# A change to a kernel

A Trainium2 kernel in raw Bass. Each change is traced through the code before it is run; then its result is given, and at the end why.

## The inputs

From the reference program:

~~~python
D_MODEL = 1024
BATCH = 1
SEQ = 512
DEPTH = 2
GRID_W = 64
CTX_LEN = 256
ROPE_THETA = 10000.0
Q_BLOCK = 128
EPS = 1e-6
CHUNK = 128
A_GROUPS = 4
A_GROUP_DIM = D_MODEL // 8
D_A = A_GROUPS * A_GROUP_DIM
B_HEADS = 8
B_KV_HEADS = 2
B_HEAD_DIM = 128
EV_A_END = 2 * D_A
EV_Q_END = EV_A_END + B_HEADS * B_HEAD_DIM
EV_K_END = EV_Q_END + B_KV_HEADS * B_HEAD_DIM
EV_IN = EV_K_END + B_KV_HEADS * B_HEAD_DIM
EV_OUT = D_A + B_HEADS * B_HEAD_DIM
D_C = D_MODEL // 2
CONV_W = 31
MLA_HEADS = 8
MLA_NOPE = 128
MLA_ROPE = 64
MLA_V = 128
Q_LORA = D_MODEL // 2
KV_LORA = D_MODEL // 4
OD_C_END = 2 * D_C
OD_Q_END = OD_C_END + Q_LORA
OD_IN = OD_Q_END + KV_LORA + MLA_ROPE
OD_OUT = D_C + MLA_HEADS * MLA_V
D_FF = 2816
FFN_CONV_W = 3
kernel_name = "hybrid_gmlp_gqa_conformer_mla_convffn_dit"
_drawn_inputs = setup_inputs
def setup_inputs(seed: int = 0) -> dict:
    key = jax.random.key(seed)
    ks = iter(jax.random.split(key, 40))
    ne, no = (DEPTH + 1) // 2, DEPTH // 2
    def nrm(shape, scale):
        return jax.random.normal(next(ks), shape, jnp.float32) * scale
    def gain(shape):
        return 1.0 + nrm(shape, 0.05)
    return dict(
        x=nrm((BATCH, SEQ, D_MODEL), 1.0),
        c=nrm((BATCH, D_MODEL), 1.0),
        ctx=nrm((BATCH, CTX_LEN, D_MODEL), 1.0),
        c_ctx=nrm((D_MODEL,), 1.0),
        mod_w=nrm((DEPTH, D_MODEL, 6 * D_MODEL), 0.5 * D_MODEL ** -0.5),
        mod_b=nrm((DEPTH, 6 * D_MODEL), 0.02),
        norm_g=gain((DEPTH, 4, D_MODEL)),
        ffn_w_in=nrm((DEPTH, D_MODEL, 2 * D_FF), D_MODEL ** -0.5),
        ffn_conv_w=nrm((DEPTH, FFN_CONV_W, D_FF), FFN_CONV_W ** -0.5),
        ffn_conv_b=nrm((DEPTH, D_FF), 0.02),
        ffn_w_out=nrm((DEPTH, D_FF, D_MODEL), D_FF ** -0.5),
        ev_w_in=nrm((ne, D_MODEL, EV_IN), D_MODEL ** -0.5),
        ev_a_ln=jnp.stack([gain((ne, D_A)), nrm((ne, D_A), 0.02)], axis=1),
        ev_w_s=nrm((ne, A_GROUPS, CHUNK, CHUNK), CHUNK ** -0.5),
        ev_b_s=1.0 + nrm((ne, A_GROUPS, CHUNK), 0.1),
        ev_qk_g=gain((ne, 2, B_HEAD_DIM)),
        ev_w_out=nrm((ne, EV_OUT, D_MODEL), EV_OUT ** -0.5),
        od_w_in=nrm((no, D_MODEL, OD_IN), D_MODEL ** -0.5),
        od_conv_w=nrm((no, CONV_W, D_C), CONV_W ** -0.5),
        od_conv_b=nrm((no, D_C), 0.02),
        od_c_ln=jnp.stack([gain((no, D_C)), nrm((no, D_C), 0.02)], axis=1),
        od_g_cq=gain((no, Q_LORA)),
        od_g_ckv=gain((no, KV_LORA)),
        od_w_uq=nrm((no, Q_LORA, MLA_HEADS * (MLA_NOPE + MLA_ROPE)), Q_LORA ** -0.5),
        od_w_ukv=nrm((no, KV_LORA, MLA_HEADS * (MLA_NOPE + MLA_V)), KV_LORA ** -0.5),
        od_w_out=nrm((no, OD_OUT, D_MODEL), OD_OUT ** -0.5),
    )
def setup_inputs(seed=0):
    import zlib
    import numpy as np
    out = dict(_drawn_inputs(seed))
    spreads = {}
    factors = {'ffn_conv_b': 7.616,
     'ev_b_s': 2.799,
     'ev_qk_g': 8.0,
     'od_conv_b': 56.976,
     'od_g_cq': 8.0,
     'od_g_ckv': 6.766,
     'od_conv_w': 3.437,
     'od_c_ln': 4.201}
    for name, (base, spread) in spreads.items():
        noise = np.random.default_rng([zlib.crc32(name.encode()), seed]).standard_normal(out[name].shape)
        drawn = base * np.exp(spread * noise) if base else spread * noise
        out[name] = jnp.asarray(drawn.astype(out[name].dtype))
    for name, factor in factors.items():
        out[name] = (out[name] * factor).astype(out[name].dtype)
    return out
~~~

## The kernel

This version passes the check below. Parts that the changes do not touch are left out, as marked.

~~~python
from contextlib import ExitStack
import numpy as np
import concourse.bass as bass
from concourse import mybir
P = 128
F32 = mybir.dt.float32
F32R = mybir.dt.float32r
ALU = mybir.AluOpType
ACT = mybir.ActivationFunctionType
AX_X = mybir.AxisListType.X
D = 1024
KD = D // P
LAT, CTX = 512, 256
TOK = LAT + CTX
LT, NT = LAT // P, TOK // P
FF = 2816
JF = FF // P
HEADS = 8
SLOT = 2048
EPS = 1e-6
KIB = 1024
N_EVZ, N_OUT, N_FF1, N_FF2, N_ODZ, N_UQ, N_UKV = 10, 6, JF, 12, 8, 3, 2
N_MOD0 = 8
EV0 = N_MOD0
EVO0 = EV0 + N_EVZ
F10 = EVO0 + N_OUT
F20 = F10 + N_FF1
OD0 = F20 + N_FF2
UQ0 = OD0 + N_ODZ
UKV0 = UQ0 + N_UQ
ODO0 = UKV0 + N_UKV
F11 = ODO0 + N_OUT
F21 = F11 + N_FF1
NSLOT = F21 + N_FF2
MODG = 6 * D // 512
# ... lines 36 to 38 left out
def build(nc, x, ctx, cvec, wpack, modw, modb, normg, ffcw, rope_ev, rope_od, qkg, aln, wsT, bs,
          odcw, odcln, gcq, gckv, out):
    es = ExitStack()
    with es:
        base = [16 * KIB + 128]
        uid = [0]
        def at(name, off, shape, dt=F32):
            return nc.alloc_sbuf_tensor_at(name, shape, dt, offset=base[0] + off)
        def sem(name):
            return es.enter_context(nc.semaphore(name))
        R_X, R_HT, R_A = 0, 24 * KIB, 72 * KIB
        R_RAW, R_WH, R_WL, R_MOD, R_GM, R_C = (138 * KIB, 154 * KIB, 170 * KIB, 186 * KIB, 194 * KIB, 202 * KIB)
        X = at("X", R_X, [P, NT, D])
        HTh = at("HTh", R_HT, [P, KD, TOK], F32R)
        HTl = at("HTl", R_HT + 24 * KIB, [P, KD, TOK], F32R)
        w_raw = [at(f"w_raw{i}", R_RAW + i * 8 * KIB, [P, SLOT]) for i in range(2)]
        w_hi = [at(f"w_hi{i}", R_WH + i * 8 * KIB, [P, SLOT], F32R) for i in range(2)]
        w_lo = [at(f"w_lo{i}", R_WL + i * 8 * KIB, [P, SLOT], F32R) for i in range(2)]
# ... lines 57 to 60 left out
        gmB = at("gmB", R_GM, [P, 2, D])
# ... lines 62 to 75 left out
        cw = const("cw", [P, 2, JF, 4])
# ... lines 77 to 82 left out
        ssq = const("ssq", [P, 64])
        rstd = const("rstd", [P, 64])
# ... lines 85 to 88 left out
        rmax = const("rmax", [P, 2])
        rsum = const("rsum", [P, 2])
        xn = at("xn", R_A, [P, NT, D])
        pre_tmp = [at(f"pre_tmp{i}", R_A + (24 + 3 * i) * KIB, [P, TOK]) for i in range(2)]
        junk = at("junk", R_A + 32 * KIB, [P, D])
        mod_raw = [at(f"mod_raw{i}", R_HT + 8 * i * KIB if i < 6 else R_A + (40 + 8 * (i - 6)) * KIB, [P, SLOT])
                   for i in range(N_MOD0)]
        A_ff = at("A_ff", R_A, [P, JF, TOK])
        A_ff_lat = at("A_ff_lat", R_A, [P, JF, LAT])
        cat_ev = at("cat_ev", R_A, [P, 12, TOK])
        cat_od = at("cat_od", R_A, [P, 12, LAT])
        a_hi = [at(f"a_hi{i}", R_HT + 3 * i * KIB, [P, TOK], F32R) for i in range(2)]
# ... lines 101 to 106 stand in the diff
        V32 = at("V32", R_A + 24 * KIB, [P, NT, 256])
        sA = at("sA", R_A + 30 * KIB, [P, 512])
        sB = at("sB", R_A + 32 * KIB, [P, 512])
        csn = at("csn", R_A + 34 * KIB, [P, 2, LT, 64])
        Zq = at("Zq", R_A + 36 * KIB, [P, NT, D])
        Kt = at("Kt", R_A + 60 * KIB, [P, NT, 256])
        qkgb = at("qkgb", R_GM, [P, 2, P])
        bsb = at("bsb", R_GM + 2 * KIB, [P, 512])
        alnb = at("alnb", R_A + 30 * KIB, [P, 2, 512])
        ws_sb = at("ws_sb", R_GM + 4 * KIB, [P, 512])
        KT = at("KT", R_HT, [P, 2, TOK])
        Vev = at("Vev", R_HT + 6 * KIB, [P, NT, 256])
        PTe = [at(f"PTe{i}", R_HT + (12 + 3 * i) * KIB, [P, TOK]) for i in range(2)]
        Pe = [at(f"Pe{i}", R_HT + (24 + 3 * i) * KIB, [P, TOK]) for i in range(3)]
        qTe = [at(f"qTe{i}", R_HT + (36 + i) * KIB, [P, P]) for i in range(2)]
        sptmp = [at(f"sptmp{i}", R_HT + (40 + 2 * i) * KIB, [P, 4, P]) for i in range(2)]
# ... lines 123 to 133 left out
        QTn = at("QTn", R_HT, [P, HEADS, LAT])
        QRT = at("QRT", R_HT + 16 * KIB, [P, 4, LAT])
        KTn = at("KTn", R_HT + 24 * KIB, [P, HEADS, TOK])
# ... lines 137 to 152 left out
        PS = es.enter_context(nc.psum_tensor("PS", [P, 8, 512], F32))
# ... lines 154 to 169 left out
        NORMS = {"pre0": NT, "pre1": NT, "pre2": NT, "pre3": LT}
        OUTS = {"evo": (12, NT), "ffo0": (JF, NT), "odo": (12, LT), "ffo1": (JF, LT)}
        def adds(stage, what):
            if stage in NORMS:
                return {"tr": KD, "hi": KD, "aff": KD, "lo_odd": KD // 2, "lo_even": KD // 2}.get(what, NORMS[stage])
            kt, tiles = OUTS[stage]
            return {"diag": len(gate_chunks(tiles)), "row": len(gate_chunks(tiles)),
                    "a_hi": 2 * kt, "a_lo": 2 * kt, "a_used": 2 * kt, "acc": 2 * tiles, "ssq": 2 * tiles,
# ... lines 178 to 180 left out
        def S(stage, what):
            name = {id(NORMS): "pre", id(OUTS): "out"}.get(id(family(stage)), stage)
            if (name, what) not in sems:
                sems[(name, what)] = sem(f"{name}_{what}")
            return sems[(name, what)]
        def since(stage, what):
            stages = family(stage)
            return sum(adds(other, what) for other in list(stages)[:list(stages).index(stage)])
# ... lines 189 to 199 left out
        def round_hi(act, n, i=None):
            r, more = n % 2, (0 if i is None else i)
# ... lines 202 to 207 left out
            nc.scalar.activation(w_hi[r][:, :], raw_slot(n)[:, :], ACT.Copy).then_inc(wh_ready, 1)
        def take_lo(dve, n, i=None):
            r, more = n % 2, (0 if i is None else i)
            dve.wait_ge(wh_ready, more * 2 + (n + 1))
            nc.vector.tensor_tensor(w_lo[r][:, :], raw_slot(n)[:, :], w_hi[r][:, :].bitcast(F32),
                                    ALU.subtract).then_inc(wl_ready, 1)
        def weights(pe, n, i=None):
            pe.wait_ge(wl_ready, (0 if i is None else i) * 2 + (n + 1))
# ... lines 216 to 224 left out
        def feature_slot(ns, n, tok, between=lambda step: None, pair=2):
            b, r = 3 * (ns % 2), n % 2
            last = None
            for mt in range(pair):
                for k in range(KD):
                    cols = slice(k * 256 + mt * P, k * 256 + mt * P + P)
# ... lines 231 to 236 left out
                    last = split_mm(outs, w_hi[r][:, cols], w_lo[r][:, cols], xs, k == 0, k == KD - 1)
            return last
        def token_slot(ns, n, tiles, width, between=lambda step: None):
            b, r = 3 * (ns % 2), n % 2
            last = None
            for t in range(tiles):
                o = PS[:, b + t // 2, (t % 2) * 256:(t % 2) * 256 + width]
                for k in range(KD):
                    between(t * KD + k)
                    wc = slice(k * 256, k * 256 + width)
                    xh, xl = HTh[:, k, t * P:(t + 1) * P], HTl[:, k, t * P:(t + 1) * P]
                    nc.tensor.matmul(o, xh, w_hi[r][:, wc], start=k == 0, stop=False)
                    nc.tensor.matmul(o, xh, w_lo[r][:, wc], start=False, stop=False)
                    last = nc.tensor.matmul(o, xl, w_hi[r][:, wc], start=False, stop=k == KD - 1)
# ... lines 251 to 253 left out
        def w_load(sp, n, i=None):
            r, more = n % 2, (0 if i is None else i)
            if n >= N_MOD0 + 2:
                sp.wait_ge(wl_ready, more * 2 + (n - 1))
            src = wpack[n] if i is None else wpack[bass.ds(i * 2 + n, 1)].rearrange("a p c -> (a p) c")
            sp.dma_start(w_raw[r][:, :], src).then_inc(landed[r], 16)
        def m_load(sp, q, i=None, step=0):
            r, more = q % 2, (0 if i is None else i)
            if q >= 2:
                sp.wait_ge(m_used, more * step + (q - 1))
            src = modw[q] if i is None else modw[bass.ds(i * step + q, 1)].rearrange("a p c -> (a p) c")
            sp.dma_start(m_raw[r][:, :], src).then_inc(m_landed[r], 16)
        def m_round(act, q, i=None):
            r, more = q % 2, (0 if i is None else i)
# ... lines 268 to 270 left out
            nc.scalar.activation(m_hi[r][:, :], m_raw[r][:, :], ACT.Copy).then_inc(m_hi_ready, 1)
        def m_split(dve, q, i=None):
            r, more = q % 2, (0 if i is None else i)
# ... lines 274 to 276 left out
        def m_product(pe, q, i=None):
            r, k, more = q % 2, q % KD, (0 if i is None else i)
# ... lines 279 to 284 left out
        def m_turn(pe, g, i=None):
            more = 0 if i is None else i
# ... lines 287 to 295 left out
        def m_rows(dve, g, i=None, bank=MODBANK):
            more = 0 if i is None else i
# ... lines 298 to 304 left out
        def m_columns(dve, g, i=None):
            more = 0 if i is None else i
            dve.wait_ge(m_sel_ready, more + (g + 1))
            layer, c0 = g // MODG, 4 * (g % MODG)
            cs = slice(c0, c0 + 4) if i is None else bass.ds(i * 4 + c0, 4)
            nc.vector.tensor_tensor(modc[:, layer, cs, :], PS[:, SELBANK, 0:8].rearrange("p (m s) -> p m s", s=2),
                                    modb_sb[:, layer, cs].unsqueeze(2).to_broadcast([P, 4, 2]), ALU.add).then_inc(m_evac, 1)
# ... lines 312 to 314 left out
        def power(pool, st, col, done="rstd", count=1):
            pool.wait_ge(S(st, "mean"), count)
            nc.gpsimd.tensor_tensor(col, col, halfneg[:, 0:col.shape[1]], ALU.pow).then_inc(S(st, done), 1)
        def prenorm_gain(dve, layer, which):
            o = 3 * which
            nc.vector.scalar_tensor_tensor(
                out=prescale[:, :, :], in0=modc[:, layer, (o + 1) * KD:(o + 2) * KD, :], scalar=1.0,
                in1=ng[:, layer, 2 * which, :].unsqueeze(2).to_broadcast([P, KD, 2]), op0=ALU.add, op1=ALU.mult)
        def pre_mean(dve, st, t):
            dve.wait_ge(S(st, "ssq"), since(st, "ssq") + t + 1)
            nc.vector.tensor_scalar(rstd[:, 8 + t:9 + t], ssq[:, 16 + t:17 + t], 1.0 / D, EPS, ALU.mult, ALU.add)\
                .then_inc(S(st, "mean"), 1)
        def pre_xn(dve, st, t):
            dve.wait_ge(S(st, "rstd"), since(st, "rstd") + t + 1)
            nc.vector.tensor_scalar(xn[:, t, :], X[:, t, :], rstd[:, 8 + t:9 + t], None, ALU.mult)\
                .then_inc(S(st, "xn"), 1)
        def prenorm_dve(dve, st, layer, which, tiles):
            o, w = 3 * which, tiles * P
            for k in range(KD):
                dve.wait_ge(S(st, "tr"), since(st, "tr") + k + 1)
                if k >= 2:
                    dve.wait_ge(S(st, "hi"), since(st, "hi") + k - 1)
                    if k % 2:
                        dve.wait_ge(S(st, "lo_odd"), since(st, "lo_odd") + k // 2)
                tmp = pre_tmp[k % 2]
                for s, (a, b) in enumerate(((0, LAT), (LAT, w))[:1 + (w > LAT)]):
                    last = nc.vector.tensor_scalar(tmp[:, a:b], pre_bank(k, s)[:, 0:b - a], prescale[:, k, s:s + 1],
                                                   modc[:, layer, o * KD + k, s:s + 1], ALU.mult, ALU.add)
                last.then_inc(S(st, "aff"), 1)
                if k % 2 == 1:
                    j = k - 1
                    dve.wait_ge(S(st, "hi"), since(st, "hi") + k)
                    nc.vector.tensor_tensor(HTl[:, j, 0:w], pre_tmp[0][:, 0:w], HTh[:, j, 0:w].bitcast(F32),
                                            ALU.subtract).then_inc(S(st, "lo_even"), 1)
                    dve.wait_ge(S(st, "lo_even"), since(st, "lo_even") + k // 2 + 1)
        def prenorm_pool(pool, st, tiles):
            w = tiles * P
            for t in range(tiles):
                pool.wait_ge(S(st, "mean"), since(st, "mean") + t + 1)
                nc.gpsimd.tensor_tensor(rstd[:, 8 + t:9 + t], rstd[:, 8 + t:9 + t], halfneg[:, 0:1], ALU.pow)\
                    .then_inc(S(st, "rstd"), 1)
            for k in range(1, KD, 2):
# ... lines 357 to 373 stand in the diff
            for k in range(KD):
                act.wait_ge(S(st, "aff"), since(st, "aff") + k + 1)
                nc.scalar.activation(HTh[:, k, 0:w], pre_tmp[k % 2][:, 0:w], ACT.Copy).then_inc(S(st, "hi"), 1)
        def pre_transposes(pe, st, k, tiles):
            if k == 0:
                pe.wait_ge(S(st, "xn"), since(st, "xn") + tiles)
            if k >= 2:
                pe.wait_ge(S(st, "aff"), since(st, "aff") + k - 1)
            for t in range(tiles):
                last = nc.tensor.transpose(pre_bank(k, t // LT)[:, t % LT * P:t % LT * P + P],
                                           xn[:, t, k * P:(k + 1) * P], ident[:, :])
            last.then_inc(S(st, "tr"), 1)
        def pre_step(pe, st, step, tiles):
# ... lines 387 to 389 left out
            if step < KD:
                if step % 2:
                    pe.wait_ge(S(st, "lo_odd"), since(st, "lo_odd") + step // 2 + 1)
                else:
                    pe.wait_ge(S(st, "lo_even"), since(st, "lo_even") + step // 2 + 1)
                if step + 2 < KD:
                    pre_transposes(pe, st, step + 2, tiles)
        def out_ktiles(kt):
            per = (kt + 3) // 4
            return [(h * per + k // 4, k % 4, h, k) for h in range(2) for k in range(kt)]
        OUTB = (0, 1, 2, 6, 7, 3)
        def out_pe(pe, st, n0, kt, tiles, before=None):
            if before is not None:
                pe.wait_ge(S(before, "evac"), JF - 1)
            for q, (s, j, h, k) in enumerate(out_ktiles(kt)):
                n = n0 + s
                if j == 0:
                    weights(pe, n)
                if 2 <= q < 2 + len(gate_chunks(tiles)):
                    if q == 2 and before is not None:
                        pe.wait_ge(S(before, "evac"), JF)
# ... lines 411 to 421 stand in the diff
                        pe.wait_ge(m_evac, 2 * MODG)
# ... lines 423 to 438 stand in the diff
                    pe.drain().then_inc(w_used, 1)
        def part_hi(act, st, q, kt, tiles, A):
            k = q % kt
            nc.scalar.activation(a_hi[q % 2][:, 0:tiles * P], A[:, k, :], ACT.Copy).then_inc(S(st, "a_hi"), 1)
        def part_lo(dve, st, q, kt, tiles, A):
            dve.wait_ge(S(st, "a_hi"), since(st, "a_hi") + q + 1)
# ... lines 445 to 457 stand in the diff
                if q >= 2 or before is None:
                    if before is not None and q == 2:
# ... lines 460 to 472 stand in the diff
                                    ng[:, layer, 2 * which + 1, :].unsqueeze(2).to_broadcast([P, KD, 2]), ALU.mult)
            chunks = gate_chunks(tiles)
            def gate_row(c):
                if 1 <= c <= len(chunks):
                    s, half = chunks[c - 1]
                    dve.wait_ge(S(st, "row"), since(st, "row") + c)
                    nc.vector.tensor_copy(gmB[:, s, half * 512:half * 512 + 512], PS[:, 4 + (c - 1) % 2, :])
                if 0 <= c < len(chunks):
                    s, half = chunks[c]
                    dve.drain()
                    nc.vector.tensor_tensor(
                        diag[:, :, :], ident[:, :].unsqueeze(1).to_broadcast([P, 4, P]),
                        gmcol[:, 4 * half:4 * half + 4, s:s + 1].to_broadcast([P, 4, P]), ALU.mult)\
                        .then_inc(S(st, "diag"), 1)
            def gated(h, t):
                dve.wait_ge(S(st, "ssq"), since(st, "ssq") + h * tiles + t + 1)
                cols = slice(h * 512, h * 512 + 512)
                nc.vector.tensor_tensor(O[:, t, cols], PS[:, OUTB[t], :], gmB[:, 0 if t < LT else 1, cols], ALU.mult)\
                    .then_inc(S(st, "o_copy"), 1)
                if h == 1:
                    nc.vector.tensor_scalar(rstd[:, t:t + 1], ssq[:, 2 * t + 1:2 * t + 2], ssq[:, 2 * t:2 * t + 1],
                                            1.0 / D, ALU.add, ALU.mult).then_inc(S(st, "mean"), 1)
            for q, (s, j, h, k) in enumerate(out_ktiles(kt)):
                gate_row(q - 2)
                if q >= 2 or before is None:
                    part_lo(dve, st, q, kt, tiles, A)
                if h == 1 and k == 0:
                    for t in range(tiles):
                        gated(0, t)
                    part = ssq[:, 0:2 * tiles].rearrange("p (t h) -> p t h", h=2)[:, :, 0]
                    nc.vector.tensor_scalar(part, part, EPS * D, None, ALU.add)
                    dve.drain()
                if j == 1:
                    if s + 1 < 2 * ((kt + 3) // 4):
                        take_lo(dve, n0 + s + 1)
                    elif n_next is not None:
# ... lines 509 to 514 left out
            def tail(t):
                if t < tiles:
                    gated(1, t)
                if 2 <= t < tiles + 2:
                    t -= 2
                    dve.wait_ge(S(st, "rstd"), since(st, "rstd") + t + 1)
                    nc.vector.scalar_tensor_tensor(out=X[:, t, :], in0=O[:, t, :], scalar=rstd[:, t:t + 1],
                                                   in1=X[:, t, :], op0=ALU.mult, op1=ALU.add).then_inc(S(st, "x"), 1)
            return tail
        def out_pool(pool, st, tiles):
            for t in range(tiles):
                pool.wait_ge(S(st, "mean"), since(st, "mean") + t + 1)
                nc.gpsimd.tensor_tensor(rstd[:, t:t + 1], rstd[:, t:t + 1], halfneg[:, 0:1], ALU.pow)\
                    .then_inc(S(st, "rstd"), 1)
        def out_then_norm_dve(dve, tail, sp, layer, which, tiles):
            for t in range(tiles + 4):
# ... lines 531 to 536 stand in the diff
                return []
            return list(range(q0, q0 + 8)) if ns == 1 else list(range(q0 + 8 + 4 * (ns - 2), q0 + 8 + 4 * (ns - 2) + 4))
        def ffn_pe(pe, st, n0, tok, q0, g0, norm):
            def slot(ns, i=None):
                n = n0 + ns
                weights(pe, n, i)
                if ns >= 2:
                    pe.wait_ge(S(st, "evac"), (0 if i is None else i * 2) + (ns - 1))
                grans = ffn_grans(ns, q0, i)
                places = (3, 4, 7, 8, 11, 12, 14, 15) if ns == 1 else (5, 7, 11, 13)
                def between(step):
                    if ns == 0:
                        pre_step(pe, norm, step, tok // P)
                    if grans and step in places:
                        m_product(pe, grans[places.index(step)], i)
                    if q0 is not None and step == 10 and ns == 2:
# ... lines 553 to 556 left out
            with pe.Fori(0, JF // 2 - 2) as i:
                slot(2, i)
                slot(3, i)
            slot(2, JF // 2 - 2)
            slot(3, JF // 2 - 2)
        def ffn_act(act, st, layer, n0, tok, q0, after):
            def slot(u, i, last=False):
# ... lines 564 to 568 left out
                ii = 0 if i is None else i
                act.wait_ge(S(st, "tap"), ii * 2 + (u + 1))
                act.wait_ge(w_used, ii * 2 + (n0 + u + 1))
                if last:
                    after()
                nc.scalar.activation(y[:, 0:LAT], PS[:, b, :], ACT.Identity, bias=cws[u2][:, 3:4], scale=cws[u2][:, 1:2])
                if tok > LAT:
                    nc.scalar.activation(y[:, LAT:TOK], PS[:, b + 2, 0:256], ACT.Identity, bias=cws[u2][:, 3:4],
                                         scale=cws[u2][:, 1:2])
# ... lines 578 to 584 left out
            with act.Fori(0, JF // 2 - 3) as i:
                slot(2, i)
                slot(3, i)
            for i in (JF // 2 - 3, JF // 2 - 2):
                slot(2, i)
                slot(3, i, i == JF // 2 - 2)
        def ffn_dve(dve, st, layer, n0, tok, A, q0, g0, after):
            def slot(u, i, last_slot=False):
                y, b, u2 = yb[u % 2], 3 * (u % 2), u % 2
                ii = 0 if i is None else i
# ... lines 595 to 597 left out
                if q0 is not None and u == 2:
# ... lines 599 to 601 left out
                if last_slot:
                    after()
                dve.wait_ge(S(st, "mid"), ii * 2 + (u + 1))
                streams = ((0, LAT, PS[:, b, :]),) + (((LAT, TOK, PS[:, b + 2, 0:256]),) if tok > LAT else ())
                for w, dst, src in ((0, 1, 0), (2, 0, 1)):
                    for a, e, g in streams:
                        n = e - a - 1
                        last = nc.vector.scalar_tensor_tensor(
                            out=y[:, a + dst:a + dst + n], in0=g[:, src:src + n], scalar=cws[u2][:, w:w + 1],
                            in1=y[:, a + dst:a + dst + n], op0=ALU.mult, op1=ALU.add)
# ... lines 612 to 626 left out
            with dve.Fori(0, JF // 2 - 3) as i:
                slot(2, i)
                slot(3, i)
            for i in (JF // 2 - 3, JF // 2 - 2):
                slot(2, i)
                slot(3, i, i == JF // 2 - 2)
# ... lines 633 to 635 left out
        def attn_pe(pe, st, odd, extra=lambda u: None):
# ... lines 637 to 643 left out
            def scores(u):
# ... lines 645 to 649 left out
                for a, e in (((0, 512), (512, 768)) if nk == NT else ((0, 256),)):
                    ks = slice(k0 * P + a, k0 * P + e)
                    o = PS[:, 2 * (u % 2) + a // 512, 0:e - a]
                    if odd:
                        qs = slice(t * P, (t + 1) * P)
                        r = slice(64 * (h % 2), 64 * (h % 2) + 64)
# ... lines 656 to 687 left out
        def attn_act(act, st, odd, scale, extra=lambda u: None):
            U = units(odd)
            PT, Pb = (PTo, Pod) if odd else (PTe, Pe)
            def q_copy(u):
# ... lines 692 to 694 left out
                nc.scalar.activation(qTe[u % 2][:, :], PS[:, 6, 0:P], ACT.Copy).then_inc(S(st, "qT"), 1)
            def exps(u):
# ... lines 697 to 700 left out
                nc.scalar.activation(Pb[u % len(Pb)][:, 0:nk * P], ps2(2 * (u % 2), nk * P), ACT.Exp,
                                     bias=rmax[:, u % 2:u % 2 + 1], scale=scale,
                                     accum_out=rsum[:, u % 2:u % 2 + 1]).then_inc(S(st, "exp"), 1)
# ... lines 704 to 707 left out
            for u, (h, t, nk, k0) in enumerate(U):
# ... lines 709 to 713 left out
                nc.scalar.activation(PT[u % 2][:, 0:nk * P], ps2(4, nk * P), ACT.Copy).then_inc(S(st, "pT"), 1)
# ... lines 715 to 717 left out
        def attn_dve(dve, st, odd, scale, cat, extra):
            U = units(odd)
            Pb = Pod if odd else Pe
            def maxima(u):
# ... lines 722 to 727 left out
                nc.vector.tensor_scalar(m, m, -scale, None, ALU.mult).then_inc(S(st, "max"), 1)
# ... lines 729 to 745 left out
        def rotate(dve, x0, x1, cs, sn, tA, tB):
# ... lines 747 to 752 left out
            nc.vector.tensor_tensor(x1, x1, tB, ALU.add)
# ... lines 754 to 760 left out
        def _(sp):
            for n in range(N_MOD0):
                if n == 6:
                    load_const(sp, "x", X[:, 0:LT, :], x.rearrange("(t p) d -> p t d", p=P))
                    load_const(sp, "x", X[:, LT:NT, :], ctx.rearrange("(t p) d -> p t d", p=P))
                sp.dma_start(mod_raw[n][:, :], wpack[n]).then_inc(mod_landed[n], 16)
            w_load(sp, EV0)
            w_load(sp, EV0 + 1)
            m_load(sp, 0)
            m_load(sp, 1)
            with sp.Fori(0, N_EVZ // 2) as i:
                for u in range(2):
                    w_load(sp, EV0 + 2 + u, i)
                    for r in range(8):
                        m_load(sp, 2 + 8 * u + r, i, 16)
            n = EV0 + 2 + N_EVZ
            with sp.Fori(0, (F10 + 2 - n) // 2) as i:
                for u in range(2):
                    w_load(sp, n + u, i)
            q = N_EVZ * KD + 2
            w_load(sp, F10 + 2)
            w_load(sp, F10 + 3)
            for r in range(8):
                m_load(sp, q + r)
            q += 8
            with sp.Fori(0, JF // 2 - 3) as i:
                for u in range(2):
                    w_load(sp, F10 + 4 + u, i)
                    for r in range(4):
                        m_load(sp, q + 4 * u + r, i, 8)
            n, q = F10 + JF - 2, q + 8 * (JF // 2 - 3)
            for u in range(2):
                w_load(sp, n + u)
                for r in range(4):
                    if q < NGRAN:
                        m_load(sp, q)
                    q += 1
            n += 2
            with sp.Fori(0, (NSLOT - n) // 2) as i:
                for u in range(2):
                    w_load(sp, n + u, i)
            if (NSLOT - n) % 2:
                w_load(sp, NSLOT - 1)
            for t in range(LT):
                sp.wait_ge(S("ffo1", "x"), since("ffo1", "x") + t + 1)
                sp.dma_start(out[t * P:(t + 1) * P, :], X[:, t, :]).then_inc(stored, 16)
            sp.wait_ge(stored, 16 * LT)
        @block.gpsimd
        def _(pool):
# ... lines 810 to 818 left out
            for qk, s in enumerate(QK_SLOTS):
                power(pool, "evz", rstd[:, 12 * qk:12 * qk + 12], count=qk + 1)
                pool.wait_ge(S("evz", "xn"), qk + 1)
# ... lines 822 to 831 left out
                for hh in range(2):
                    x0, x1 = pairs[hh][:, :, :, 0], pairs[hh][:, :, :, 1]
                    nc.gpsimd.tensor_tensor(x0, x0, tA[:, hh], ALU.subtract)
                    nc.gpsimd.tensor_tensor(x1, x1, tB[:, hh], ALU.add)
# ... lines 836 to 838 left out
            for c in range(NT):
                pool.wait_ge(S("gate", "bias"), c + 1)
                cc = cat_ev[:, 0:4, c * P:(c + 1) * P]
# ... lines 842 to 844 left out
            out_pool(pool, "evo", NT)
            prenorm_pool(pool, "pre1", NT)
            out_pool(pool, "ffo0", NT)
            prenorm_pool(pool, "pre2", NT)
            power(pool, "odq", rstd[:, 0:LT])
            power(pool, "odkv", rstd[:, 16:16 + NT])
            barrier(pool)
            barrier(pool)
            out_pool(pool, "odo", LT)
            prenorm_pool(pool, "pre3", LT)
            out_pool(pool, "ffo1", LT)
        @block.scalar
        def _(act):
# ... lines 858 to 868 left out
            nc.scalar.activation(s4v[:, :, 0:2], sT[:, :, :], ACT.Copy).then_inc(S("init", "silu"), 1)
            for n in range(N_MOD0):
                round_hi(act, n)
                if n == 6:
                    const_ready(act, "x", 2)
                    prenorm_squares(act, "pre0", NT, junk)
# ... lines 875 to 883 left out
            for s in range(N_EVZ):
# ... lines 885 to 890 left out
                if s in QK_SLOTS:
                    qk = QK_SLOTS.index(s)
                    act.wait_ge(S("evz", "copy"), s + 1)
                    for t in range(NT):
                        for hh in range(2):
                            c = 12 * qk + 2 * t + hh
                            j4 = (2 * t + hh) % 4
                            nc.scalar.activation(Zv[:, 0, j4 * P:(j4 + 1) * P], qk_head(s, hh)[:, t, :], ACT.Square,
                                                 accum_out=ssq[:, c:c + 1])
                        if t % 2:
                            act.drain()
                    act.drain().then_inc(S("evz", "ssq"), 1)
# ... lines 903 to 910 left out
                    load_const(act, "aln", alnb[:, :, :], aln)
                if s in (8, 9):
                    act.wait_ge(w_used, EV0 + s + 1)
                    for mt in range(2):
                        g = 2 * (s - 8) + mt
                        nc.scalar.activation(cat_ev[:, g, 0:LAT], PS[:, b + mt, :], ACT.Gelu_apprx_tanh)
                        nc.scalar.activation(cat_ev[:, g, LAT:TOK], PS[:, b + 2, mt * 256:mt * 256 + 256],
                                             ACT.Gelu_apprx_tanh)
            barrier(act)
            nc.scalar.activation(Vev[:, :, :], V32[:, :, :], ACT.Copy)
            for g in range(2):
                act.wait_ge(S("gate", "ktr"), g + 1)
                nc.scalar.activation(KT[:, g, :], ps2(6, TOK), ACT.Copy).then_inc(S("gate", "kT"), 1)
# ... lines 924 to 931 stand in the diff
                for q in range(2):
# ... lines 933 to 940 stand in the diff
                round_hi(act, OD0 + s + 1)
                if s < 4:
                    act.wait_ge(w_used, OD0 + s + 1)
                    if s >= 2:
                        act.wait_ge(S("odz", "evac"), s - 1)
                    nc.scalar.activation(sg[s % 2][:, :], PS[:, 3 * (s % 2) + 1, :], ACT.Sigmoid)\
                        .then_inc(S("odz", "sg"), 1)
                if s == 6:
                    act.wait_ge(S("odz", "evac"), 6)
                    for t in range(LT):
                        nc.scalar.activation(sg[t % 2][:, :], zq[:, t, :], ACT.Square, accum_out=ssq[:, t:t + 1])
                        if t % 2:
                            act.drain()
                    act.drain().then_inc(S("odq", "ssq"), 1)
            act.wait_ge(S("odz", "evac"), 8)
            for t in range(NT):
                nc.scalar.activation(sg[t % 2][:, 0:256], zkv[:, t, 0:256], ACT.Square, accum_out=ssq[:, 16 + t:17 + t])
                if t % 2:
                    act.drain()
            act.drain().then_inc(S("odkv", "ssq"), 1)
            for k in range(6):
                act.wait_ge(S("odn", "aff"), k + 1)
                if k < 4:
                    nc.scalar.activation(cqh[:, k, :], ev_t[k % 2][:, 0:LAT], ACT.Copy).then_inc(S("odn", "hi"), 1)
                else:
                    nc.scalar.activation(ckh[:, k - 4, :], ev_t[k % 2][:, :], ACT.Copy).then_inc(S("odn", "hi"), 1)
# ... lines 967 to 972 left out
            def channel_norm(u):
                if u == CLN + 1:
                    for j in range(4):
                        act.wait_ge(S("cln", "cent"), j + 1)
                        nc.scalar.activation(sqs[j][:, :], cat_od[:, j, :], ACT.Square).then_inc(S("cln", "sq"), 1)
                if u == CLN + 3:
                    act.wait_ge(S("cln", "var"), 1)
                    nc.scalar.activation(nh_b[:, :], rs_b[:, :], ACT.Sqrt).then_inc(S("cln", "rstd"), 1)
                if u == CLN + 5:
                    for j in range(4):
                        act.wait_ge(S("cln", "nrm"), j + 1)
                        nc.scalar.activation(cat_od[:, j, :], cat_od[:, j, :], ACT.Silu, bias=ccln[:, j, 1:2],
# ... lines 985 to 995 stand in the diff
            for n in range(N_MOD0):
                g, r = n // 2, n % 2
                weights(pe, n)
                if r == 0 and g > 1:
                    pe.wait_ge(m_row_ready, g - 1)
                for kk in range(4):
                    k, cols = 4 * r + kk, slice(kk * 512, kk * 512 + 512)
                    nc.tensor.matmul(PS[0:S4W, first_bank(g), :], s4_wide(k), w_hi[r][:, cols], start=k == 0, stop=False)
                    last = nc.tensor.matmul(PS[0:S4W, first_bank(g), :], s4_wide(k), w_lo[r][:, cols], start=False,
                                            stop=k == KD - 1)
                last.then_inc(w_used, 1)
                if r == 0 and g > 0:
# ... lines 1008 to 1012 left out
            pe.wait_ge(S("pre0", "lo_odd"), since("pre0", "lo_odd") + KD // 2)
# ... lines 1014 to 1031 left out
            for c in range(NT):
# ... lines 1033 to 1035 left out
                last.then_inc(S("gate", "sp"), 1)
# ... lines 1037 to 1046 left out
            out_pe(pe, "evo", EVO0, 12, NT)
            ffn_pe(pe, "ff0", F10, TOK, N_EVZ * KD, 4 + N_EVZ, "pre1")
            out_pe(pe, "ffo0", F20, JF, NT, "ff0")
            for s in range(N_ODZ):
                n = OD0 + s
# ... lines 1052 to 1054 left out
                if s < 4:
                    last = feature_slot(s, n, LAT, lambda step: pre_step(pe, "pre2", step, NT) if s == 0 else None)
# ... lines 1057 to 1062 left out
            pe.wait_ge(S("odq", "xn"), 1)
# ... lines 1064 to 1067 left out
            pe.wait_ge(S("odkv", "xn"), 1)
# ... lines 1069 to 1082 left out
            for s in range(2):
                n = UQ0 + s
                weights(pe, n)
                for hh in range(4):
# ... lines 1087 to 1089 left out
                    for k in range(4):
                        cols = slice(k * 512 + hh * P, k * 512 + (hh + 1) * P)
                        last = split_mm([PS[:, h % 4, :]], w_hi[n % 2][:, cols], w_lo[n % 2][:, cols],
# ... lines 1093 to 1100 left out
            for t in range(LT):
                for k in range(4):
                    wc, tc = slice(k * 512, k * 512 + 512), slice(t * P, (t + 1) * P)
                    nc.tensor.matmul(PS[:, 4 + t, :], cqh[:, k, tc], w_hi[n % 2][:, wc], start=k == 0, stop=False)
                    nc.tensor.matmul(PS[:, 4 + t, :], cqh[:, k, tc], w_lo[n % 2][:, wc], start=False, stop=False)
                    last = nc.tensor.matmul(PS[:, 4 + t, :], cql[:, k, tc], w_hi[n % 2][:, wc], start=False, stop=k == 3)
# ... lines 1107 to 1109 left out
            for s in range(2):
                n = UKV0 + s
                weights(pe, n)
                for hh in range(4):
# ... lines 1114 to 1117 left out
                    for k in range(2):
                        cols = slice(k * 1024 + hh * P, k * 1024 + (hh + 1) * P)
                        last = split_mm([PS[:, b, :], PS[:, b + 1, 0:256]], w_hi[n % 2][:, cols], w_lo[n % 2][:, cols],
# ... lines 1121 to 1123 left out
                for t in range(NT):
# ... lines 1125 to 1130 left out
                    for k in range(2):
                        wc, tc = slice(k * 1024 + 512, k * 1024 + 1024), slice(t * P, (t + 1) * P)
                        nc.tensor.matmul(o, ckh[:, k, tc], w_hi[n % 2][:, wc], start=k == 0, stop=False)
                        nc.tensor.matmul(o, ckh[:, k, tc], w_lo[n % 2][:, wc], start=False, stop=False)
                        last = nc.tensor.matmul(o, ckl[:, k, tc], w_hi[n % 2][:, wc], start=False, stop=k == 1)
# ... lines 1136 to 1144 left out
            def channel_sums(u):
                if u == CLN:
                    pe.wait_ge(S("cln", "conv"), 1)
                    for j in range(4):
                        last = nc.tensor.matmul(PS[:, 6, :], ones[:, :], cat_od[:, j, :], start=j == 0, stop=j == 3)
# ... lines 1150 to 1157 left out
            out_pe(pe, "odo", ODO0, 12, LT)
            ffn_pe(pe, "ff1", F11, LAT, None, None, "pre3")
            out_pe(pe, "ffo1", F21, JF, LT, "ff1")
        @block.vector
        def _(dve):
# ... lines 1163 to 1167 left out
            nc.vector.tensor_tensor(sel[0:4, :], ident[0:4, 0:2], ident[0:4, 2:4], ALU.add)
# ... lines 1169 to 1183 left out
            for t in range(NT + 1):
                if t < NT:
                    pre_mean(dve, "pre0", t)
                if t:
                    pre_xn(dve, "pre0", t - 1)
# ... lines 1189 to 1194 left out
            for s in range(N_EVZ):
# ... lines 1196 to 1198 left out
                if qk is not None:
                    dve.wait_ge(S("evz", "ssq"), qk + 1)
                    nc.vector.tensor_scalar(rstd[:, 12 * qk:12 * qk + 12], ssq[:, 12 * qk:12 * qk + 12], 1.0 / P, EPS,
                                            ALU.mult, ALU.add).then_inc(S("evz", "mean"), 1)
# ... lines 1203 to 1207 left out
                if qk is not None:
                    dve.wait_ge(S("evz", "rstd"), qk + 1)
                    for t in range(NT):
                        for hh in range(2):
                            z, c = qk_head(s - 1, hh)[:, t, :], 12 * qk + 2 * t + hh
                            last = nc.vector.scalar_tensor_tensor(out=z, in0=z, scalar=rstd[:, c:c + 1],
                                                                  in1=qkgb[:, 1 if s == 1 else 0, :], op0=ALU.mult,
                                                                  op1=ALU.mult)
                    last.then_inc(S("evz", "xn"), 1)
# ... lines 1217 to 1230 left out
                if s == 8:
# ... lines 1232 to 1238 left out
                    nc.vector.tensor_scalar(lnmv[:, :, 1], lnmv[:, :, 1], 1.0, EPS, ALU.mult, ALU.add)\
                        .then_inc(S("vln", "mean"), 1)
                    dve.wait_ge(S("vln", "rstd"), 1)
# ... lines 1242 to 1246 left out
                    for op, row in ((ALU.mult, 0), (ALU.add, 1)):
# ... lines 1248 to 1252 left out
            for c in range(NT):
                dve.wait_ge(S("gate", "sp"), c + 1)
                if c >= 2:
                    dve.wait_ge(S("gate", "gated"), c - 1)
                nc.vector.tensor_tensor(sptmp[c % 2][:, :, :], PS[:, c, :].rearrange("p (g q) -> p g q", q=P),
                                        bsb[:, :].rearrange("p (g q) -> p g q", q=P), ALU.add)\
                    .then_inc(S("gate", "bias"), 1)
            barrier(dve)
            attn_dve(dve, "eva", False, P ** -0.5, cat_ev, lambda u: None)
# ... lines 1262 to 1283 left out
            for s in range(N_ODZ):
# ... lines 1285 to 1287 left out
                if s == 7:
                    dve.wait_ge(S("odq", "ssq"), 1)
                    nc.vector.tensor_scalar(rstd[:, 0:LT], ssq[:, 0:LT], 1.0 / 512, EPS, ALU.mult, ALU.add)\
                        .then_inc(S("odq", "mean"), 1)
                    dve.wait_ge(S("odq", "rstd"), 1)
                    for t in range(LT):
                        last = nc.vector.tensor_scalar(zq[:, t, :], zq[:, t, :], rstd[:, t:t + 1], None, ALU.mult)
                    last.then_inc(S("odq", "xn"), 1)
                b = 3 * (s % 2)
                dve.wait_ge(w_used, OD0 + s + 1)
# ... lines 1298 to 1323 left out
            dve.wait_ge(S("odkv", "ssq"), 1)
# ... lines 1325 to 1342 left out
            dve.wait_ge(S("odkv", "rstd"), 1)
            for t in range(NT):
                last = nc.vector.tensor_scalar(zkv[:, t, 0:256], zkv[:, t, 0:256], rstd[:, 16 + t:17 + t], None, ALU.mult)
            last.then_inc(S("odkv", "xn"), 1)
# ... lines 1347 to 1394 left out
            def conv_and_norm(u):
# ... lines 1396 to 1412 left out
                if u == CLN + 4:
                    dve.wait_ge(S("cln", "rstd"), 1)
# ... lines 1415 to 1440 left out
def _slots_out(w):
    kt = w.shape[0] // P
# ... lines 1443 to 1449 left out
def _k_cols(w, cols):
    kt = w.shape[0] // P
# ... lines 1452 to 1512 left out
~~~

## The check

Each version is built for the chip and then run in the instruction-level simulator with its race detector on. The run must end, and the outputs must be finite and agree with the reference within bounds. A version can fail by a data race, a semaphore race, a deadlock, NaN or inf, wrong values, a read of memory that it has not written, or a refusal by the build. The simulator fills memory that was never written with NaN and refuses most reads of bytes that still belong to an earlier tile.

## Change 1, to the kernel above

~~~diff
--- before.py
+++ after.py
@@ -101,6 +101,7 @@
         a_lo = [at(f"a_lo{i}", R_HT + (6 + 3 * i) * KIB, [P, TOK], F32R) for i in range(2)]
         O = at("O", R_HT + 12 * KIB, [P, NT, D])
         diag = at("diag", R_HT + 36 * KIB, [P, 4, P])
+        junk3 = at("junk3", R_HT + 44 * KIB, [P, D])
         junk2 = at("junk2", R_HT + 40 * KIB, [P, D])
         yb = [at(f"yb{i}", R_GM + 3 * i * KIB, [P, TOK]) for i in range(2)]
         Zv = at("Zv", R_A + 12 * KIB, [P, NT, 512])
@@ -357,17 +358,10 @@
                 pool.wait_ge(S(st, "hi"), since(st, "hi") + k + 1)
                 nc.gpsimd.tensor_tensor(HTl[:, k, 0:w], pre_tmp[1][:, 0:w], HTh[:, k, 0:w].bitcast(F32),
                                         ALU.subtract).then_inc(S(st, "lo_odd"), 1)
-        def prenorm_squares(act, st, tiles, scratch, after=None):
-            for t in range(tiles + (0 if after is None else 2)):
-                if t < tiles:
-                    if after is not None:
-                        act.wait_ge(S(after, "x"), since(after, "x") + t + 1)
-                    nc.scalar.activation(scratch[:, :], X[:, t, :], ACT.Square, accum_out=ssq[:, 16 + t:17 + t])\
-                        .then_inc(S(st, "ssq"), 1)
-                if after is not None and t >= 2:
-                    act.wait_ge(S(st, "rstd"), since(st, "rstd") + t - 1)
-                    nc.scalar.activation(xn[:, t - 2, :], X[:, t - 2, :], ACT.Copy, scale=rstd[:, 6 + t:7 + t])\
-                        .then_inc(S(st, "xn"), 1)
+        def prenorm_squares(act, st, tiles, scratch):
+            for t in range(tiles):
+                nc.scalar.activation(scratch[:, :], X[:, t, :], ACT.Square, accum_out=ssq[:, 16 + t:17 + t])\
+                    .then_inc(S(st, "ssq"), 1)
                 act.drain()
         def prenorm_act(act, st, tiles):
             w = tiles * P
@@ -411,11 +405,17 @@
                     pe.wait_ge(S(st, "diag"), since(st, "diag") + q - 1)
                     nc.tensor.matmul(PS[:, 4 + q % 2, :], ones[:, :], diag[:, :, :].rearrange("p a b -> p (a b)"),
                                      start=True, stop=True).then_inc(S(st, "row"), 1)
-                pe.wait_ge(S(st, "a_lo"), since(st, "a_lo") + q + 1)
                 if h == 1 and k == kt - 2:
                     continue
-                both = [(q - 1, j - 1, k - 1), (q, j, k)] if h == 1 and k == kt - 1 else [(q, j, k)]
-                for t in range(tiles):
+                steps = [(q, j, k, t) for t in range(tiles)]
+                if h == 1 and k == kt - 1:
+                    steps = sorted([(q - 1, j - 1, k - 1, t) for t in range(tiles)] + steps,
+                                   key=lambda x: (x[3] + (3 if x[0] == q else 0), -x[0]))
+                waited = set()
+                for qq, jj, kk, t in steps:
+                    if qq not in waited:
+                        pe.wait_ge(S(st, "a_lo"), since(st, "a_lo") + qq + 1)
+                        waited.add(qq)
                     if h == 1 and k == 0:
                         pe.wait_ge(S(st, "o_copy"), since(st, "o_copy") + t + 1)
                     if q == 0 and before is not None and OUTB[t] == 7:
@@ -423,16 +423,15 @@
                     if q == 0 and before is not None and OUTB[t] == 3:
                         pe.wait_ge(S(before, "evac"), JF)
                     tc, o = slice(t * P, (t + 1) * P), PS[:, OUTB[t], :]
-                    for qq, jj, kk in both:
-                        wc = slice(jj * 512, jj * 512 + 512)
-                        ah, al = a_hi[qq % 2][:, tc], a_lo[qq % 2][:, tc]
-                        nc.tensor.matmul(o, ah, w_hi[n % 2][:, wc], start=kk == 0, stop=False)
-                        nc.tensor.matmul(o, ah, w_lo[n % 2][:, wc], start=False, stop=False)
-                        last = nc.tensor.matmul(o, al, w_hi[n % 2][:, wc], start=False, stop=kk == kt - 1)
-                    if k == kt - 1:
+                    wc = slice(jj * 512, jj * 512 + 512)
+                    ah, al = a_hi[qq % 2][:, tc], a_lo[qq % 2][:, tc]
+                    nc.tensor.matmul(o, ah, w_hi[n % 2][:, wc], start=kk == 0, stop=False)
+                    nc.tensor.matmul(o, ah, w_lo[n % 2][:, wc], start=False, stop=False)
+                    last = nc.tensor.matmul(o, al, w_hi[n % 2][:, wc], start=False, stop=kk == kt - 1)
+                    if kk == kt - 1:
                         last.then_inc(S(st, "acc"), 1)
                 if k == kt - 1:
-                    pe.drain().then_inc(S(st, "a_used"), len(both))
+                    pe.drain().then_inc(S(st, "a_used"), 1 + h)
                 else:
                     last.then_inc(S(st, "a_used"), 1)
                 if j == 3 or k == kt - 1:
@@ -445,13 +444,12 @@
             nc.vector.tensor_tensor(a_lo[q % 2][:, 0:tiles * P], A[:, q % kt, :], a_hi[q % 2][:, 0:tiles * P].bitcast(F32),
                                     ALU.subtract).then_inc(S(st, "a_lo"), 1)
         def out_act(act, st, n0, kt, tiles, A, n_next, before=None):
-            def squares(h):
-                for t in range(tiles):
-                    act.wait_ge(S(st, "acc"), since(st, "acc") + h * tiles + t + 1)
-                    nc.scalar.activation(junk2[:, (t % 2) * 512:(t % 2) * 512 + 512], PS[:, OUTB[t], :], ACT.Square,
-                                         accum_out=ssq[:, 2 * t + h:2 * t + h + 1]).then_inc(S(st, "ssq"), 1)
-                    if t % 2:
-                        act.drain()
+            def square(h, t):
+                act.wait_ge(S(st, "acc"), since(st, "acc") + h * tiles + t + 1)
+                nc.scalar.activation(junk2[:, (t % 2) * 512:(t % 2) * 512 + 512], PS[:, OUTB[t], :], ACT.Square,
+                                     accum_out=ssq[:, 2 * t + h:2 * t + h + 1]).then_inc(S(st, "ssq"), 1)
+                if t % 2:
+                    act.drain()
             for q, (s, j, h, k) in enumerate(out_ktiles(kt)):
                 if q >= 2:
                     act.wait_ge(S(st, "a_used"), since(st, "a_used") + q - 1)
@@ -460,13 +458,27 @@
                         act.wait_ge(S(before, "evac"), JF)
                     part_hi(act, st, q, kt, tiles, A)
                 if h == 1 and k == 0:
-                    squares(0)
+                    for t in range(tiles):
+                        square(0, t)
                 if j == 1:
                     if s + 1 < 2 * ((kt + 3) // 4):
                         round_hi(act, n0 + s + 1)
                     elif n_next is not None:
                         round_hi(act, n_next)
-            squares(1)
+            return lambda t: square(1, t)
+        def out_then_norm_act(act, square, st, sp, tiles):
+            for t in range(tiles + 3):
+                if t < tiles:
+                    square(t)
+                if t >= 3:
+                    act.wait_ge(S(st, "x"), since(st, "x") + t - 2)
+                    nc.scalar.activation(junk3[:, :], X[:, t - 3, :], ACT.Square, accum_out=ssq[:, 13 + t:14 + t])\
+                        .then_inc(S(sp, "ssq"), 1)
+                if 5 <= t < tiles + 3:
+                    act.wait_ge(S(sp, "rstd"), since(sp, "rstd") + t - 4)
+                    nc.scalar.activation(xn[:, t - 5, :], X[:, t - 5, :], ACT.Copy, scale=rstd[:, 3 + t:4 + t])\
+                        .then_inc(S(sp, "xn"), 1)
+                act.drain()
         def out_dve(dve, st, n0, kt, tiles, A, layer, which, n_next, before=None):
             gate = 3 * which + 2
             nc.vector.tensor_tensor(gmcol[:, :, :], modc[:, layer, gate * KD:(gate + 1) * KD, :],
@@ -531,6 +543,8 @@
                 tail(t)
                 if t >= 4:
                     pre_mean(dve, sp, t - 4)
+            for t in range(tiles - 2, tiles):
+                pre_xn(dve, sp, t)
             prenorm_dve(dve, sp, layer, which, tiles)
         def ffn_grans(ns, q0, i=None):
             if q0 is None or ns == 0 or (isinstance(i, int) and ns + 2 * i >= 20):
@@ -924,8 +938,8 @@
             barrier(act)
             attn_act(act, "eva", False, P ** -0.5)
             barrier(act)
-            out_act(act, "evo", EVO0, 12, NT, cat_ev, F10)
-            prenorm_squares(act, "pre1", NT, junk2, "evo")
+            square = out_act(act, "evo", EVO0, 12, NT, cat_ev, F10)
+            out_then_norm_act(act, square, "evo", "pre1", NT)
             prenorm_act(act, "pre1", NT)
             def parts_0_1(st, stage, kt, tiles, A):
                 act.wait_ge(S(stage, "evac"), 2)
@@ -933,8 +947,8 @@
                     part_hi(act, st, q, kt, tiles, A)
             const_ready(act, "late", 5)
             ffn_act(act, "ff0", 0, F10, TOK, N_EVZ * KD, lambda: parts_0_1("ffo0", "ff0", JF, NT, A_ff))
-            out_act(act, "ffo0", F20, JF, NT, A_ff, OD0, "ff0")
-            prenorm_squares(act, "pre2", NT, junk2, "ffo0")
+            square = out_act(act, "ffo0", F20, JF, NT, A_ff, OD0, "ff0")
+            out_then_norm_act(act, square, "ffo0", "pre2", NT)
             load_const(act, "csd", csd[:, :, :, :], rope_od)
             prenorm_act(act, "pre2", NT)
             for s in range(N_ODZ):
@@ -985,11 +999,13 @@
                                              scale=ccln[:, j, 0:1])
             attn_act(act, "oda", True, 192 ** -0.5, channel_norm)
             barrier(act)
-            out_act(act, "odo", ODO0, 12, LT, cat_od, F11)
-            prenorm_squares(act, "pre3", LT, junk2, "odo")
+            square = out_act(act, "odo", ODO0, 12, LT, cat_od, F11)
+            out_then_norm_act(act, square, "odo", "pre3", LT)
             prenorm_act(act, "pre3", LT)
             ffn_act(act, "ff1", 1, F11, LAT, None, lambda: parts_0_1("ffo1", "ff1", JF, LT, A_ff_lat))
-            out_act(act, "ffo1", F21, JF, LT, A_ff_lat, None, "ff1")
+            square = out_act(act, "ffo1", F21, JF, LT, A_ff_lat, None, "ff1")
+            for t in range(LT):
+                square(t)
         @block.tensor
         def _(pe):
             pe.wait_ge(S("init", "s4"), 1)
~~~

### Trace

**1. The diff, hunk by hunk.**
- `junk3` is a new [P, 1024] F32 tensor at R_HT + 44 KiB.
- `prenorm_squares` loses `after`, the wait on x, and the ACT writes of `xn`.
- `out_pe`: the `a_lo` wait moves after the `continue` and becomes one per q. The last two k tiles are sorted into a new order over banks OUTB. `a_used` gets `1 + h`.
- `out_act`: `squares(h)` becomes `square(h, t)`, and the second half is returned as a lambda.
- `out_then_norm_act` is new. It interleaves `square(1, t)`, the squares of X, and `xn` for tiles 0 to tiles-3.
- `out_then_norm_dve`: DVE writes the last two `xn` tiles.
- Four call sites change: evo, ffo0, odo, ffo1.

**2. junk3 bytes.** It spans 44 to 48 KiB of R_HT, and HTh plus HTl fill 0 to 48. In the out stage a_hi and a_lo take 0–12, O 12–36, diag 36–38, junk2 40–44. Nothing live there overlaps. HTl[:, 6] (42–45) and HTl[:, 7] (45–48) do share it.

Could an ffn matmul still be reading HTl when junk3 is first written? That write follows `act.wait_ge(S(st, "x"), ...)`. x follows gated, which follows acc of the out stage, issued by PE after its ffn matmuls, and matmuls complete in program order. For odo, KTn (24–48) lies below, and `barrier(act)` precedes.

On the far side, the Pool and DVE writes of HTl[:, 7] and [:, 6] wait on `hi`, which ACT raises after `act.drain()`. The bytes are ordered on both sides, and junk3 is never read.

**3. PE order at the end, NT = 6.** With key `(t + 3 if qq == q, -qq)` the list runs: (q-1,0), (q-1,1), (q-1,2), then key 3 gives (q,0) and (q-1,3), key 4 (q,1), (q-1,4), key 5 (q,2), (q-1,5), then (q,3), (q,4), (q,5). In each bank q-1 comes before q, so `stop=kk == kt - 1` comes last. With LT = 4 the order is (q-1,0..2), (q,0), (q-1,3), (q,1..3), also correct. The groups lie in different banks, so no start flag clears another's bits, and neither kk is 0 here.

**4. Weights for the pair.** Do q-1 and q share a slot? For kt = 12, k = 10 and 11 give j = 2, 3 with s = h*3 + 2. For kt = 22, k = 20 and 21 give j = 0, 1 with s = h*6 + 5. `if j == 0: weights(pe, n)` stands before the `continue`, so n is ready and `jj` indexes the right 512 columns.

**5. a_lo and a_used counts.** At q = 2kt-1, PE waits a_lo for q-1 before the first step and for q before (q,0). ACT's `part_hi` of the last q waits `a_used` q-1, which counts parts 0 to q-2, all incremented. Part q-1 waits q-2. Nothing waits for the skipped increment. The drain then adds 2, as `len(both)` did. For h = 0 it adds 1. The total stays 2*kt.

**6. acc.** `if kk == kt - 1: last.then_inc(S(st, "acc"), 1)` fires only on q steps, in t order, once per tile. For h = 0, steps hold only q, giving six. Total 2*tiles.

Does acc of tile 0 now arrive while PE works on other tiles in a harmful way? ACT reads bank OUTB[0] and PE writes the others. DVE's gated follows ACT by the ssq wait. PE reads a_hi, a_lo and weights, while DVE writes O and X: disjoint. xn (R_A 0–24) overlays A_ff or the cats, but acc of tile 0 needs a_lo for the last q, so every read of A by ACT and DVE is over.

**7. ACT against DVE and Pool, NT = 6.** The danger is Pool's order: `out_pool` takes all six means before `prenorm_pool` makes any pre rstd. The first ACT wait on pre rstd is at t = 5, count 1, after `square(5)` in the same trip. DVE at t = 5 then runs gated(1,5) and makes the sixth mean, so Pool proceeds.
- ACT t = 3: square(3), then x count 1, given by DVE tail(2), which needs gated(1,2) and Pool rstd 1. Both are available.
- DVE t = 4: gated(1,4) needs ACT square(4). Before that ACT is at t = 3, waiting on x 1 from DVE t = 2. Then pre_mean(0) needs the X square from ACT t = 3.
- DVE t = 5: gated(1,5) needs ACT t = 5, before which ACT t = 4 waits on x 2 from DVE t = 3.
- ACT t = 8: x count 6 from DVE t = 7, then xn(3) needs pre rstd 4, from pre_mean(3) at DVE t = 7, which needs X square 3 of ACT t = 6. DVE t = 9, pre_mean(5), needs the X square of ACT t = 8, issued before that trip's rstd wait.

With LT = 4, t = 5 and 6 come after all squares. No cycle.

**8. Indices.** X[t-3] goes to ssq column 13+t = 16+(t-3). xn[t-5] uses rstd column 3+t = 8+(t-5) and count t-4. ACT covers 0 to tiles-3; DVE covers tiles-2 and tiles-1. Each tile is written once.

**9. The xn semaphore with two producers.** PE waits `since(st, "xn") + tiles`, the sum of all increments of ACT (tiles-2) and DVE (2), so no partial mix can meet it. `since` counts NORMS[stage] per stage, and pre0 makes NT through pre_xn. The next stage's increments come only after PE has consumed this one.

**10. DVE's own read after write.** The Trainium skill's VectorE page says that the pipeline flush does not make a same-engine read-after-write safe. pre_xn reads X[:, t], written by tail on DVE. It waits pre rstd t+1, which follows Pool, pre_mean, ACT's square, and x on the producing instruction. The chain closes it. rstd[:, 8+t] comes from Pool under the same wait. Its immediate neighbour, pre_mean(tiles-1), writes that column, and Pool waits `mean` first.

**11. ACT neighbours and removed waits.** junk2 halves alternate with a drain every trip, as does junk3. ACT previously waited for every pre rstd; now it waits for tiles-2. Afterwards `prenorm_act` waits `aff`, which follows DVE's pre_xn through `tr`. The csd load for ffo0 follows x count 6, so gmB and O reads are done; csd's address is left out. ffo1 calls square for four tiles, as before.

**12. Weighing.** No fault is found. The riskiest new access is DVE's pre_xn of the last two tiles sharing the xn count with ACT, closed by `pe.wait_ge(S(st, "xn"), since(st, "xn") + tiles)`. A remaining doubt lies in the unseen csd and `pre_bank` lines. The forecast is that the version passes.

Verdict before the run: it passes the check (chance of passing: 88 in 100).

### Result

The version passed the check.

## Why change 1 passed

A near version deadlocked:

~~~text
DeadlockException: Deadlock detected!
simulate(): machine quiescent with 55 timeline(s) still parked — deadlock:
  core 0 I-12536: parked on SemWait { wait: SyncWait { sync_type: semaphore, id: 169, ant_name: Some("out_ssq"), wait_mode: sem_ge_imm, wait_value: Some(23), wait_reg: None }, receive_overhead_ns: 7 }
  core 0 I-13868: parked on SemWait { wait: SyncWait { sync_type: semaphore, id: 103, ant_name: Some("wl_ready"), wait_mode: sem_ge_reg, wait_value: None, wait_reg: Some("SP_tmp_514") }, receive_overhead_ns: 0 }
[cut]
~~~

From that version to this one:

~~~diff
--- before.py
+++ after.py
@@ -472,5 +472,5 @@
                     square(t)
                 if t >= 3:
-                    act.wait_ge(S(st, "x"), since(st, "x") + since(st, "x") + t - 2)
+                    act.wait_ge(S(st, "x"), since(st, "x") + t - 2)
                     nc.scalar.activation(junk3[:, :], X[:, t - 3, :], ACT.Square, accum_out=ssq[:, 13 + t:14 + t])\
                         .then_inc(S(sp, "ssq"), 1)
~~~

The easiest break is the new interleaving of ACT and DVE in `out_then_norm_act`: from t = 3 ACT waits for DVE's `x` before it issues the next `square(t)`, while DVE's `gated(1, t)` waits for that square. The line that keeps it right is `act.wait_ge(S(st, "x"), since(st, "x") + t - 2)`. At t = 3 it asks for the stage's first `x`, which `tail(2)` gives after only three second-half squares.

The near version adds `since(st, "x")` twice. In evo that offset is 0 and nothing changes. In ffo0 it is likely 6 (the `adds` entry for `x` is left out; six tiles each increment once), so t = 3 asks for 13 instead of 7. DVE can issue `x` only in `tail(2)` and `tail(3)`, reaching 8. Then `gated(1, 4)` waits for `out_ssq` at 12 + 6 + 4 + 1 = 23, the value in the message. ACT has given 22 and never reaches `square(4)`. The message names the wait on 23; ACT's parked wait on `x` is not printed in it, so that half is likely. The `wl_ready` wait is likely a follower.

The rule comes from the code: a threshold on a shared semaphore must equal the earlier stages' total, once, plus this stage's count.

The trace in hindsight. The forecast was right. Step 7 decided it: its trip-by-trip order, "square(3), then x count 1, given by DVE tail(2)", is the order that the near version breaks.

Step 10 is inexact: "Its immediate neighbour, pre_mean(tiles-1), writes that column". What follows `pre_mean(tiles-1)` at once is `pre_xn(tiles-2)`, which reads `rstd` column 8 + tiles-2, while that mean writes 8 + tiles-1. The column's reader is the second added call. The `rstd` wait covers both calls, so the conclusion stands.

Step 7 did not test the `since` offset of the second and later stages; it counted from 0. Steps 11 and 12 left the address of `csd` and the lines of `pre_bank` open as not printed; the pass shows no conflict there in the simulator. The chip was not run.

To carry over. When a change makes one engine wait inside a loop whose later trips feed the engine it waits for, work out the threshold with real numbers for a second stage too, where the running offset of a shared semaphore is no longer 0.
